# A change to a kernel

A Trainium2 kernel in raw Bass. Each change is traced through the code before it is run; then its result is given, and at the end why.

## The inputs

From the reference program:

~~~python
D_MODEL = 1024
BATCH = 1
SEQ = 256
DEPTH = 2
CHUNK = 64
QBLK = 128
HEAD_DIM = 64
NORM_EPS = 1e-6
A_HEADS = 4
A_QK_WIDTH = A_HEADS * 2 * HEAD_DIM
A_VDIM = 2 * HEAD_DIM
A_WIDTH = A_HEADS * A_VDIM
B_HEADS = 8
B_WIDTH = B_HEADS * HEAD_DIM
C_HEADS = 8
C_KV_HEADS = 2
C_GROUP = C_HEADS // C_KV_HEADS
C_WIDTH = C_HEADS * HEAD_DIM
C_KV_WIDTH = C_KV_HEADS * HEAD_DIM
WINDOW = 128
WIN_CHUNKS = WINDOW // CHUNK
D_HEADS = 8
D_WIDTH = D_HEADS * HEAD_DIM
D_LEFT_CHUNKS = 8
D_BAND = (D_LEFT_CHUNKS + 1) * CHUNK
REL_MAX = 256
REL_SIZE = REL_MAX + CHUNK
EVEN_SPLITS = (A_QK_WIDTH, A_QK_WIDTH, A_WIDTH, A_WIDTH, B_WIDTH, B_WIDTH, B_WIDTH, B_WIDTH, B_HEADS)
ODD_SPLITS = (C_WIDTH, C_KV_WIDTH, C_KV_WIDTH, C_WIDTH, D_WIDTH, D_WIDTH, D_WIDTH, D_WIDTH)
P_EVEN = sum(EVEN_SPLITS)
P_ODD = sum(ODD_SPLITS)
MIX_EVEN = A_WIDTH + B_WIDTH
MIX_ODD = C_WIDTH + D_WIDTH
N_MIXERS = 2
ROPE_THETA = 500000.0
EPS = 1e-6
A_HEADS_2 = 16
A_KV_HEADS = 4
A_HEAD_DIM = 64
B_V = 64
def setup_inputs(seed=0):
    out = dict(first_inputs(seed))
    for name, value in second_inputs(seed + 1).items():
        if name != "x":
            out[name + "_2"] = value
    return out
def setup_inputs(seed=0):
    import zlib
    import numpy as np
    out = dict(_drawn_inputs(seed))
    spreads = {}
    factors = {'a_lambda_k2': 5.091,
     'c_q_norm_g': 2.712,
     'c_sinks': 5.803,
     'd_q_norm_g': 3.039,
     'd_k_norm_g': 3.623,
     'b_q_norm_2': 8.0,
     'b_kv_norm_2': 8.0,
     'final_norm_2': 2.856}
    for name, (base, spread) in spreads.items():
        noise = np.random.default_rng([zlib.crc32(name.encode()), seed]).standard_normal(out[name].shape)
        drawn = base * np.exp(spread * noise) if base else spread * noise
        out[name] = jnp.asarray(drawn.astype(out[name].dtype))
    for name, factor in factors.items():
        out[name] = (out[name] * factor).astype(out[name].dtype)
    return out
~~~

## The kernel

This version passes the check below. Parts that the changes do not touch are left out, as marked.

~~~python
import math
from contextlib import ExitStack
import numpy as np
import concourse.bass as bass
from concourse import mybir
from concourse.alu_op_type import AluOpType as ALU
F32 = mybir.dt.float32
F32R = mybir.dt.float32r
I32 = mybir.dt.int32
ACT = mybir.ActivationFunctionType
AX = mybir.AxisListType
P = 128
SEQ = 256
T = SEQ // P
DM = 1024
KC = DM // P
HD = 64
EPS = 1e-6
MASKED = -1e30
HIDDEN = -3e38
TAKEN = -3.3e38
N_EVEN, N_ODD, N_DSA, N_MLA = 4104, 3328, 2120, 672
Q_LORA, KV_LORA, ROPE = 384, 256, 32
# ... lines 24 to 26 left out
BLOCK = 512
# ... lines 28 to 30 left out
R_LAM, R_FB, R_SINK, R_FREQ = 0, 256, 264, 272
ROW_PARAMS = R_FREQ + 24
def weight_units():
    units, first = [], {}
# ... lines 35 to 64 left out
def program(nc, w, x_in, gain_rows, row_params, positions, rel_band, final_gain, out, upto=99):
    units, first = weight_units()
    mm_after, act_after, dve_after, pair_of = [], [], [], []
    mm = act_n = dve_n = blocks = 0
    block_evacs = []
    for _, kind, _, _, _, _, parts in units:
# ... lines 71 to 85 left out
        matrix, _, row, kc, c, n, _ = units[u]
        return w[matrix][row * P:(row + kc) * P, c:c + n].rearrange("(k p) n -> p k n", p=P)
    ctx = ExitStack()
    with ctx:
        def sb(name, shape, dt=F32):
            return ctx.enter_context(nc.sbuf_tensor(name, shape, dt))
        def sem(name):
            return ctx.enter_context(nc.semaphore(name))
        x = sb("x", [P, T, DM])
        raw = [sb(f"raw{i}", [P, 4096]) for i in range(2)]
        w_hi = [sb(f"w_hi{i}", [P, 4096], F32R) for i in range(2)]
        w_lo = [sb(f"w_lo{i}", [P, 4096], F32R) for i in range(2)]
        h_hi = sb("h_hi", [P, KC, SEQ], F32R)
        h_lo = sb("h_lo", [P, KC, SEQ], F32R)
        mix = sb("mix", [P, T, DM])
# ... lines 101 to 117 left out
        R_WIDTH = [2, 32, 8, 2, 20, 2, 2, 2, 4, 2, 2, 32, 32]
        ms = [sb(f"ms{i}", [P, n]) for i, n in enumerate(R_WIDTH)]
        rstd = [sb(f"rstd{i}", [P, n]) for i, n in enumerate(R_WIDTH)]
# ... lines 121 to 123 left out
        both = ExitStack()
        with both:
            def sa(name, shape, dt=F32):
                return both.enter_context(nc.sbuf_tensor(name, shape, dt))
# ... lines 128 to 146 left out
        with mlpb:
            def sm(name, shape, dt=F32):
                return mlpb.enter_context(nc.sbuf_tensor(name, shape, dt))
# ... lines 150 to 154 left out
        bank = [ctx.enter_context(nc.psum_tensor(f"bank{i}", [P, BLOCK], F32)) for i in range(8)]
# ... lines 156 to 159 left out
        hi_split, lo_split = sem("hi_split"), sem("lo_split")
        mm_done, evac_act, evac_dve = sem("mm_done"), sem("evac_act"), sem("evac_dve")
# ... lines 162 to 166 left out
        turned, hi_turned, lo_turned = sem("turned"), sem("hi_turned"), sem("lo_turned")
        x_ready, mix_ready = sem("x_ready"), sem("mix_ready")
# ... lines 169 to 173 left out
        relu_done, sq_done, u_hi_done, u_lo_done = sem("relu_done"), sem("sq_done"), sem("u_hi_done"), sem("u_lo_done")
# ... lines 175 to 187 left out
        TURNS = {"even": (8, gcols, G_EVEN), "even_mix": (8, g_mix, 0), "odd": (8, gcols, G_ODD), "odd_mix": (8, 0.5, 0),
                 "dsa": (8, gcols, G_DSA), "dsa_mix": (8, None, 0), "mlp0": (8, gcols, G_MLP0), "mla": (8, gcols, G_MLA),
                 "latent": (5, gcols, G_QL), "mla_mix": (8, None, 0), "mlp1": (8, gcols, G_MLP1)}
        turn_base, n = {}, 0
        for name, (chunks, _, _) in TURNS.items():
# ... lines 193 to 200 stand in the diff
        z_odd = z[:, 0:T * N_ODD].rearrange("p (t n) -> p t n", t=T)
        z_dsa = z[:, 0:T * N_DSA].rearrange("p (t n) -> p t n", t=T)
        z_mla = tab[:, 0:T * N_MLA].rearrange("p (t n) -> p t n", t=T)
        q_full = z[:, 0:T * Q_UP].rearrange("p (t n) -> p t n", t=T)
# ... lines 205 to 216 left out
        def wait_from(e, s, value):
            if not isinstance(value, int) or value > 0:
                e.wait_ge(s, value)
        def load_unit(e, u, i=None, per=0):
            matrix, kind, row, kc, c, n, _ = units[u]
# ... lines 222 to 236 left out
        def split_hi(e, u, i=None, per=0):
            if u >= len(units):
                return
            slot, size = u % 2, units[u][3] * units[u][5]
            if i is None:
                e.wait_ge(raw_loaded[slot], 16 * (u // 2 + 1))
                if u >= 2:
                    e.wait_ge(mm_done, mm_after[u - 2])
            else:
                e.wait_ge(raw_loaded[slot], i * (8 * per) + 16 * (u // 2 + 1))
                e.wait_ge(mm_done, i * (mm_after[u - 2 + per] - mm_after[u - 2]) + mm_after[u - 2])
            e.activation(w_hi[slot][:, 0:size], raw[slot][:, 0:size], ACT.Copy).then_inc(hi_split, 1)
        def split_lo_half(e, u, half):
            slot, size = u % 2, units[u][3] * units[u][5] // 2
            cols = slice(half * size, (half + 1) * size)
            e.wait_ge(hi_split, u + 1)
            ins = e.tensor_tensor(w_lo[slot][:, cols], raw[slot][:, cols], w_hi[slot][:, cols].bitcast(F32), ALU.subtract)
            if half:
                ins.then_inc(lo_split, 1)
        def split_lo(e, u, i=None, per=0):
            if u >= len(units):
                return
            slot, size = u % 2, units[u][3] * units[u][5]
            e.wait_ge(hi_split, u + 1 if i is None else i * per + (u + 1))
            e.tensor_tensor(w_lo[slot][:, 0:size], raw[slot][:, 0:size], w_hi[slot][:, 0:size].bitcast(F32),
                            ALU.subtract).then_inc(lo_split, 1)
# ... lines 263 to 266 left out
        def turn_pe(e, name, src, c0=0, c1=None):
            chunks = TURNS[name][0]
            for c in range(c0, chunks if c1 is None else c1):
                for t in range(T):
                    last = e.transpose(bank[4 + c // 2][:, (c % 2) * SEQ + t * P:(c % 2) * SEQ + (t + 1) * P],
                                       src[:, t, c * P:(c + 1) * P], ident[:, :])
                if c % 2 or c == chunks - 1:
                    last.then_inc(turned, 1)
        def x_mm_done(name):
            return mm_after[first[{"odd": "even_out", "dsa": "odd_out", "mlp0": "dsa_out", "mlp1": "mla_out"}[name]] + 1]
        def turn_act(e, name):
            chunks, gain, g0 = TURNS[name]
            if X_READY.get(name, (None,))[0] is evac_dve:
                e.wait_ge(mm_done, x_mm_done(name))
            for c in range(chunks):
                if c % 2 == 0:
                    e.wait_ge(turned, turn_base[name] + c // 2 + 1)
                scale = turn_scale(gain, g0 + c)
# ... lines 285 to 293 stand in the diff
                ins = e.scalar_tensor_tensor(out=h_lo[:, c, :], in0=bank[4 + c // 2][:, (c % 2) * SEQ:(c % 2 + 1) * SEQ],
                                             scalar=scale, in1=h_hi[:, c, :].bitcast(F32), op0=ALU.mult, op1=ALU.subtract)
                if c % 2 or c == chunks - 1:
                    ins.then_inc(lo_turned, 1)
        def wait_turned(e, name):
            e.wait_ge(lo_turned, turn_base[name] + (TURNS[name][0] + 1) // 2)
        def unit_pe(e, u, i=None, per=0, chunk0=0, fresh=None):
            _, kind, _, kc, _, n, parts = units[u]
            slot = u % 2
            hi = w_hi[slot][:, 0:kc * n].rearrange("p (k n) -> p k n", k=kc)
            lo = w_lo[slot][:, 0:kc * n].rearrange("p (k n) -> p k n", k=kc)
            e.wait_ge(lo_split, u + 1 if i is None else i * per + (u + 1))
            for b, (c0, cn) in enumerate(parts):
                j = pair_of[u] + b
                if j >= 2:
                    a, d = block_evacs[j - 2]
                    if i is None:
                        wait_from(e, evac_act, a)
                        wait_from(e, evac_dve, d)
                    else:
                        a1, d1 = block_evacs[j - 2 + per]
                        assert a1 - a in (0, per) and d1 - d == per
                        e.wait_ge(evac_act, i * per + a)
                        e.wait_ge(evac_dve, i * per + d)
                for t in range(T):
                    dst = bank[2 * (j % 2) + t][:, 0:cn]
                    for k in range(kc):
                        if fresh and t == 0 and b == 0:
                            e.wait_ge(lo_turned, turn_base[fresh] + (chunk0 + k) // 2 + 1)
                        h, l = h_hi[:, chunk0 + k, t * P:(t + 1) * P], h_lo[:, chunk0 + k, t * P:(t + 1) * P]
                        e.matmul(dst, h, hi[:, k, c0:c0 + cn], start=(k == 0), stop=False)
# ... lines 325 to 330 stand in the diff
            lo = w_lo[u % 2][:, 0:KC * n].rearrange("p (k n) -> p k n", k=KC)
            if e0 == 0:
                e.wait_ge(lo_split, u + 1)
                a, d = block_evacs[j - 2]
                wait_from(e, evac_act, a)
                wait_from(e, evac_dve, d)
            for piece in range(e0, e1):
                t = piece // 4
                dst = bank[2 * (j % 2) + t][:, 0:n]
                for k in range(2 * (piece % 4), 2 * (piece % 4) + 2):
# ... lines 341 to 343 left out
                    last = e.matmul(dst, l, hi[:, k, :], start=False, stop=(k == KC - 1))
            if e1 == 8:
                last.then_inc(mm_done, 1)
# ... lines 347 to 349 left out
        def unit_z_act(e, u, dst, scale, i=None, per=0):
            for b, (c0, cn) in enumerate(units[u][6]):
                j = pair_of[u] + b
                e.wait_ge(mm_done, mm_value(u, b, i, per))
                c = units[u][4] + c0 if i is None else i * (per * units[u][5]) + (units[u][4] + c0)
                e.activation(dst[:, 0, bass.ds(c, cn)], bank[2 * (j % 2)][:, 0:cn], ACT.Copy, scale=scale).then_inc(evac_act, 1)
        def unit_z_dve(e, u, dst, scale, i=None, per=0):
            for b, (c0, cn) in enumerate(units[u][6]):
                j = pair_of[u] + b
                e.wait_ge(mm_done, mm_value(u, b, i, per))
                c = units[u][4] + c0 if i is None else i * (per * units[u][5]) + (units[u][4] + c0)
                e.tensor_scalar(dst[:, 1, bass.ds(c, cn)], bank[2 * (j % 2) + 1][:, 0:cn], scale, None, ALU.mult).then_inc(evac_dve, 1)
        def unit_x_dve(e, u):
            j, c = pair_of[u], units[u][4]
# ... lines 364 to 369 stand in the diff
            def after(self, ins):
                ins.then_inc(self.s, 1)
                self.n += 1
                self.e.wait_ge(self.s, self.n)
        def x_squares_act(e, r):
            for t in range(T):
                ins = e.activation(mix[:, t, :], x[:, t, :], ACT.Square, scale=DM ** -0.5, accum_out=ms[r][:, t:t + 1])
            ins.then_inc(ms_ready[r], 1)
        def guess_act(e, order, r, count=1):
# ... lines 379 to 381 left out
            e.activation(rstd[r][:, :], r_log[:, 0:n], ACT.Exp, scale=-0.5).then_inc(guess_ready[r], 1)
# ... lines 383 to 433 left out
        def scores_pe(e, g, p, mla=False):
# ... lines 435 to 483 left out
        def turn_probs_pe(e, g, p, ready, value, comps=2):
# ... lines 485 to 497 left out
        def attend_pe(e, g, p, value, width=HD, comps=2):
# ... lines 499 to 560 left out
        def static_out(kind, i):
            if kind == "B":
                v = mix[:, :, 512 + 128 * i:640 + 128 * i].rearrange("p t (c d) -> p c t d", c=2)
            elif kind == "C":
                v = mix[:, :, 0:512].rearrange("p t (c s) -> p c t s", c=2)[:, :, :, 64 * i:64 * i + 64]
            else:
                v = mix[:, :, 512 + 128 * i:640 + 128 * i].rearrange("p t (c d) -> p c t d", c=2)
            return v
# ... lines 569 to 576 stand in the diff
            while at < end:
                stop = min(end, (at // 8 + 1) * 8)
                pieces.append((FIRST_FILL[kinds] + at // 8, at % 8, at % 8 + stop - at))
                at = stop
            return pieces
        def slot_ends(kinds, n, which):
            return [u for u, _, e1 in slot_pieces(kinds, n, which) if e1 == 8]
# ... lines 584 to 589 left out
        def _(sp):
            sp.dma_start(mix[0:GAIN_ROWS, 0, 0:P], gain_rows).then_inc(rows_loaded, 16)
# ... lines 592 to 637 left out
        def _(pool):
# ... lines 639 to 719 left out
            for p in range(2):
                kbuf = ks_mla[p].rearrange("p (c t d) -> p c t d", c=2, t=T)
                for c in range(2):
                    ins = pool.tensor_copy(kbuf[:, c, :, HD:96], z_mla[:, :, 640:672])
            ins.then_inc(kr_staged, 1)
            pool.wait_ge(evac_act, act_after[first["kv_up"]])
            pool.wait_ge(evac_dve, dve_after[first["kv_up"]])
            def stage_latent(g, p, i):
                stage_wait_pool(pool, g)
                for buf, full, step, n in ((qs_mla[p], q_full, 96, 96), (ks_mla[p], kv_full, 128, 64)):
                    dst = buf.rearrange("p (c t d) -> p c t d", c=2, t=T)[:, :, :, 0:n]
                    src = full[:, :, bass.ds(i * (2 * step), 2 * step)].rearrange("p t (c s) -> p c t s", c=2)[:, :, :, 0:n]
                    last = pool.tensor_copy(dst, src)
                last.then_inc(staged, 1)
# ... lines 734 to 737 left out
        def _(pe):
            pe.wait_ge(consts, 1)
            pe.wait_ge(rows_loaded, 16)
            pe.transpose(bank[0][:, 0:GAIN_ROWS], mix[0:GAIN_ROWS, 0, 0:P], ident[0:GAIN_ROWS, 0:GAIN_ROWS]).then_inc(gains_turned, 1)
            def project(u0, count, trips=0, chunk0=0, fresh=None):
                if trips:
                    with pe.Fori(0, trips) as i:
                        for j in range(2):
                            unit_pe(pe, u0 + j, i, 2, chunk0)
# ... lines 747 to 762 stand in the diff
                    if kind == "A":
                        turn_probs_pe(pe, g, g % 2, diff_done, g + 1, comps=1)
                    else:
                        turn_probs_pe(pe, g, g % 2, probs_done, g + 1)
# ... lines 767 to 783 left out
                    fill(n, 1)
                name, g = {"AB": "even_mix", "CD": "odd_mix"}[kinds], pairs[-1][2]
                layer = 1 if kinds == "AB" else 2
                pe.wait_ge(first_gated, layer)
# ... lines 788 to 798 stand in the diff
            pe.wait_ge(even_tables, 4)
            for t in range(T):
                for s in range(t + 1):
                    last = pe.matmul(bank[1][:, 256 + 8 * t:264 + 8 * t], upper[:, s, t * P:(t + 1) * P], logf[:, 3, s, :],
                                     start=(s == 0), stop=(s == t))
            last.then_inc(cum_done, 1)
            for h in range(8):
                for s in range(T):
                    last = pe.matmul(bank[4 + h // 2][:, (h % 2) * SEQ:(h % 2 + 1) * SEQ], qkT[s][:, h * P:(h + 1) * P],
                                     upper[:, s, :], start=(s == 0), stop=(s == 1))
            last.then_inc(cum_done, 1)
            unit_eighths_pe(pe, 2, 0, 4)
            pe.wait_ge(cum_ready, 1)
            unit_eighths_pe(pe, 2, 4, 8)
# ... lines 813 to 834 stand in the diff
            for i in range(4):
                for t in range(T):
                    pe.transpose(bank[4 + i // 2][:, (i % 2) * SEQ + t * P:(i % 2) * SEQ + (t + 1) * P],
                                 z_dsa[:, t, 1536 + P * i:1536 + P * (i + 1)], ident[:, :])
            pe.wait_ge(ki_staged, 1)
            for t in range(T):
                last = pe.transpose(bank[6][:, t * P:(t + 1) * P], ks[0][:, t * P:(t + 1) * P], ident[:, :])
            last.then_inc(index_turned, 1)
            unit_eighths_pe(pe, u + 2, 4, 8)
            def logits(heads):
                for h in heads:
# ... lines 846 to 850 left out
                    pe.matmul(bank[4 + h % 4][:, 256:384], q[:, 0:P], k[:, 0:P], start=True, stop=True).then_inc(logits_done, 1)
# ... lines 852 to 881 left out
            turn_pe(pe, "dsa_mix", mix)
            project(first["dsa_out"], 2, fresh="dsa_mix")
            if upto < 4:
# ... lines 885 to 891 stand in the diff
                    lo = w_lo[slot][:, :].rearrange("p (k n) -> p k n", k=KC)
                    pe.wait_ge(lo_split, v + 1 if i is None else i * 4 + (v + 1))
                    relus = 2 * FF_BLOCKS * m + 2 * (b - 1)
# ... lines 895 to 903 stand in the diff
                            pe.matmul(dst, wh, h_lo[:, k, :], start=False, stop=False)
                            last = pe.matmul(dst, wl, h_hi[:, k, :], start=False, stop=(k == KC - 1))
                        if f % 2:
                            last.then_inc(mm_done, 1)
                def down(v, b, i=None, begins=False, ends=False):
                    slot = v % 2
                    hi = w_hi[slot][:, :].rearrange("p (k n) -> p k n", k=4)
                    lo = w_lo[slot][:, :].rearrange("p (k n) -> p k n", k=4)
                    pe.wait_ge(lo_split, v + 1 if i is None else i * 4 + (v + 1))
                    blocks_done = 2 * FF_BLOCKS * m + 2 * (b + 1)
                    pe.wait_ge(u_lo_done, blocks_done if i is None else i * 4 + blocks_done)
                    for c in range(4):
                        for t in range(T):
                            uh, ul = u_hi[b % 2][:, c, t * P:(t + 1) * P], u_lo[b % 2][:, c, t * P:(t + 1) * P]
                            for half in range(2):
# ... lines 919 to 923 left out
                                last = pe.matmul(dst, ul, hi[:, c, cols], start=False, stop=z_, skip_group_check=True)
                    last.then_inc(mm_done, 1)
# ... lines 926 to 935 left out
                up(u + 13, 7)
                down(u + 14, 6)
                down(u + 15, 7, ends=True)
# ... lines 939 to 946 stand in the diff
            turn_pe(pe, "latent", z_mla)
            project(u, 2, fresh="latent")
            wait_turned(pe, "latent")
            project(first["kv_up"], 1, chunk0=Q_LORA // P)
# ... lines 951 to 959 left out
        def _(act):
# ... lines 961 to 963 left out
            def project(u0, count, dst, scale, trips=0):
                if trips:
                    with act.Fori(0, trips) as i:
                        for j in range(2):
                            split_hi(act, u0 + j + 1, i, 2)
                            unit_z_act(act, u0 + j, dst, scale, i, 2)
                else:
                    for j in range(count):
                        split_hi(act, u0 + j + 1)
                        unit_z_act(act, u0 + j, dst, scale)
            def project_x(u0):
                for j in range(2):
                    split_hi(act, u0 + j + 1)
            def first_unit(name, r, u, dst):
                turn_act(act, name)
                split_hi(act, u + 1)
                act.wait_ge(*X_READY[name])
# ... lines 981 to 983 left out
                unit_z_act(act, u, dst, rstd[r][:, 0:1])
            def static_attention(kinds, scales):
                pairs = static_pairs(kinds)
# ... lines 987 to 999 stand in the diff
                        pt_evac_act(act, g, g % 2)
# ... lines 1001 to 1006 stand in the diff
                act.activation(mix[:, :, at:at + n], v[:, :, c0:c0 + n], ACT.Square, scale=HD ** -0.5).then_inc(squares_ready, 1)
            def tanh_act(kinds, half):
                v, spots = (z_even, ((1536, 0), (3584, 2048))) if kinds == "AB" else (z_odd, ((768, 0), (2816, 1280)))
                unit = FIRST_FILL[kinds] + (3, 4)[half] - (kinds == "CD")
                src, to = spots[half]
                act.wait_ge(evac_act, act_after[unit])
                act.wait_ge(evac_dve, dve_after[unit])
                act.activation(v[:, :, to:to + 512], v[:, :, src:src + 512], ACT.Tanh, scale=0.5)\
                    .then_inc((tanh_first, tanh_second)[half], 1)
            def beside_act(kinds, n):
                if kinds == "AB":
# ... lines 1018 to 1023 left out
                    if n == 4:
                        act.wait_ge(heads_out, PAIRS["A"] + 4)
                        act.activation(z_even[:, :, 512:1024], mix[:, :, 0:512], ACT.Square, scale=P ** -0.5).then_inc(squares_ready, 1)
# ... lines 1027 to 1111 left out
            def mlp(m):
                r, u = (6, 9)[m], first[f"mlp{m}"]
                turn_act(act, f"mlp{m}")
                act.wait_ge(*X_READY[f"mlp{m}"])
                x_squares_act(act, r)
                guess_act(act, order, r)
                def up(v, b, i=None):
# ... lines 1119 to 1125 stand in the diff
                        act.activation(u_hi[b % 2][:, 2 * j:2 * j + 2, :], sq[j][:, :].rearrange("p (f q) -> p f q", f=2),
                                       ACT.Copy).then_inc(u_hi_done, 1)
                up(u, 0)
                up(u + 1, 1)
                split_hi(act, u + 3)
# ... lines 1131 to 1145 left out
            act.wait_ge(evac_dve, dve_after[first["q_up"] - 1])
            act.wait_ge(evac_act, act_after[first["q_up"] - 1])
            turn_act(act, "latent")
            split_hi(act, first["q_up"] + 1)
            for t in range(T):
                act.activation(mix[:, t, 0:Q_LORA], z_mla[:, t, 0:Q_LORA], ACT.Square, scale=Q_LORA ** -0.5,
                               accum_out=ms[8][:, t:t + 1])
                ins = act.activation(mix[:, t, Q_LORA:640], z_mla[:, t, Q_LORA:640], ACT.Square, scale=KV_LORA ** -0.5,
# ... lines 1154 to 1166 left out
            act.wait_ge(*X_READY["final"])
# ... lines 1168 to 1170 left out
        def _(dve):
            order = Order(dve, dve_order)
            dve.wait_ge(gains_turned, 1)
            dve.tensor_copy(gcols[:, :], bank[0][:, 0:GAIN_ROWS]).then_inc(gains_ready, 1)
            dve.wait_ge(gains_ready, 1)
            dve.tensor_scalar(g_mix[:, 0:4], gcols[:, G_SUB:G_SUB + 1].to_broadcast([P, 4]), 0.5 * (1.0 - LAM_INIT), None, ALU.mult)
            for j in range(4):
                ins = dve.tensor_scalar(g_qk[:, j:j + 1], gcols[:, G_HEAD + 2 * j:G_HEAD + 2 * j + 1],
                                        gcols[:, G_HEAD + 2 * j + 1:G_HEAD + 2 * j + 2], HD ** -0.5, ALU.mult, ALU.mult)
            ins.then_inc(gains_ready, 1)
            split_lo(dve, 0)
            def project(u0, count, dst, scale, trips=0):
                if trips:
                    with dve.Fori(0, trips) as i:
                        for j in range(2):
                            split_lo(dve, u0 + j + 1, i, 2)
                            unit_z_dve(dve, u0 + j, dst, scale, i, 2)
                else:
# ... lines 1189 to 1200 stand in the diff
                unit_z_dve(dve, u, dst, rstd[r][:, 1:2])
            def static_attention(kinds):
                pairs = static_pairs(kinds)
                def maxima(kind, i, g):
# ... lines 1205 to 1208 left out
                def difference(i, g):
# ... lines 1210 to 1213 left out
                    for t, cols in ((1, slice(0, 256)), (0, slice(256, 384))):
                        ins = dve.tensor_scalar(sc[p][1][:, cols], sc[p][1][:, cols], inv_sum[p][:, 2 + t:3 + t], None, ALU.mult)
                    order.after(ins)
                    for t, cols in ((1, slice(0, 256)), (0, slice(256, 384))):
                        ins = dve.scalar_tensor_tensor(out=sc[p][0][:, cols], in0=sc[p][0][:, cols], scalar=inv_sum[p][:, t:t + 1],
                                                       in1=sc[p][1][:, cols], op0=ALU.mult, op1=ALU.add)
                    ins.then_inc(diff_done, 1)
# ... lines 1221 to 1233 left out
                        return
                    heads_out_dve(dve, g, p, static_out(kind, i))
                dst, r = (z_even, 0) if kinds == "AB" else (z_odd, 3)
                for n, (kind, i, g) in enumerate(pairs):
# ... lines 1238 to 1259 stand in the diff
                dve.wait_ge(tanh_second, 1 if kinds == "AB" else 2)
                order.after(dve.scalar_tensor_tensor(out=th, in0=th, scalar=1.0, in1=v[:, :, g0:g0 + 512],
                                                     op0=ALU.add, op1=ALU.mult))
                dve.tensor_tensor(mix[:, :, 512:768], mix[:, :, 512:768], th[:, :, 0:256], ALU.mult).then_inc(mix_ready, 1)
                out(*pairs[-1])
                dve.wait_ge(heads_out, pairs[-1][2] + 1)
                dve.tensor_tensor(mix[:, :, 768:1024], mix[:, :, 768:1024], th[:, :, 256:512], ALU.mult).then_inc(mix_ready, 1)
# ... lines 1267 to 1270 left out
            def beside_dve(kinds, n, late):
                at = (kinds, n, late)
                if at == ("AB", 2, 1):
                    group_sums(11, 0, mix[:, :, 512:1024], 8, HD, 3).then_inc(squares_read, 1)
                if at == ("AB", 2, 1):
                    group_sums(11, 8, mix[:, :, 512:1024], 8, HD, 4).then_inc(ms_ready[11], 1)
# ... lines 1277 to 1290 left out
            for j in range(2):
                ins = dve.tensor_tensor_reduce(r_tmp[:, 0:HD], rowp[:, R_LAM + 128 * j:R_LAM + 128 * j + HD],
# ... lines 1293 to 1316 left out
            for t in range(T):
                ins = dve.tensor_scalar(angle[:, t, :], rowp[:, R_FREQ:R_FREQ + 24], pos[:, t:t + 1], None, ALU.mult)
# ... lines 1319 to 1322 left out
            c1 = 6.28125
# ... lines 1324 to 1336 left out
            dve.tensor_copy(cum[:, :, :], bank[1][:, 256:272].rearrange("p (t h) -> p t h", t=T)).then_inc(cum_ready, 1)
# ... lines 1338 to 1340 left out
            def forget_biases(heads):
                for h in heads:
# ... lines 1343 to 1345 left out
                    ins = dve.scalar_tensor_tensor(out=bias_b[:, h, 256:384], in0=b[:, 0:P], scalar=cum[:, 0, h:h + 1],
# ... lines 1347 to 1351 left out
            group_sums(1, 8, mix[:, :, 512:1024], 8, HD, 2).then_inc(ms_ready[1], 1)
            forget_biases(range(5, 8)).then_inc(bias_ready, 1)
            newton_dve(dve, order, 1)
            split_lo(dve, 4)
            unit_z_dve(dve, 3, z_even, rstd[0][:, 1:2])
# ... lines 1357 to 1363 stand in the diff
            project(first["odd_in"] + 1, 1, z_odd, rstd[3][:, 1:2])
            group_sums(4, 0, mix[:, :, 0:640], 10, HD, 6).then_inc(ms_ready[4], 1)
            newton_dve(dve, order, 4)
            split_lo(dve, first["odd_in"] + 3)
            unit_z_dve(dve, first["odd_in"] + 2, z_odd, rstd[3][:, 1:2])
# ... lines 1369 to 1375 stand in the diff
            first_unit("dsa", 5, u, z_dsa)
            project(u + 1, 1, z_dsa, rstd[5][:, 1:2])
            def rope(groups):
                parts = []
                for v, f0, half, at in groups:
# ... lines 1381 to 1390 left out
                    last = dve.tensor_tensor(tmp[3], a, sin, ALU.mult)
                    parts.append((a, b, tmp))
                order.after(last)
                for a, b, tmp in parts:
                    dve.tensor_tensor(a, tmp[0], tmp[1], ALU.subtract)
                    last = dve.tensor_tensor(b, tmp[2], tmp[3], ALU.add)
# ... lines 1397 to 1409 left out
            def logits(heads):
                for h in heads:
                    dve.wait_ge(logits_relu, h + 1)
                    for t, cols in halves:
                        if h == 0:
                            ins = dve.tensor_scalar(score[:, cols], rl[:, 0, cols], wi[:, t, 0:1], None, ALU.mult)
                        else:
                            ins = dve.scalar_tensor_tensor(out=score[:, cols], in0=rl[:, h % 2, cols], scalar=wi[:, t, h:h + 1],
# ... lines 1418 to 1423 left out
            for t, cols in halves:
                ins = dve.scalar_tensor_tensor(out=score[:, cols], in0=chunked[:, SEQ - (cols.stop - cols.start):],
                                               scalar=HIDDEN / MASKED, in1=score[:, cols], op0=ALU.mult, op1=ALU.add)
            order.after(ins)
            for taken in range(TOPK // 8):
# ... lines 1429 to 1435 left out
                for t, cols in halves:
                    ins = dve.max(best[:, t, :], score[:, cols])
                order.after(ins)
                for t, cols in halves:
                    ins = dve.match_replace(score[:, cols], best[:, t, :], score[:, cols], TAKEN)
# ... lines 1441 to 1463 left out
            def sparse_out(i):
                return mix[:, :, :].rearrange("p t (c s) -> p c t s", c=2)[:, :, :, bass.ds(i * HD, HD)]
            def latent_out(i):
# ... lines 1467 to 1478 stand in the diff
                    base = 2 * FF_BLOCKS * m + 2 * b
                    if base > 0:
                        dve.wait_ge(u_lo_done, base if i is None else i * 4 + base)
                    for j in range(2):
                        dve.wait_ge(relu_done, base + j + 1 if i is None else i * 4 + (base + j + 1))
                        dve.tensor_tensor(sq[j][:, :], relu[j][:, :], relu[j][:, :], ALU.mult).then_inc(sq_done, 1)
                    for j in range(2):
                        dve.wait_ge(u_hi_done, base + j + 1 if i is None else i * 4 + (base + j + 1))
# ... lines 1487 to 1493 left out
                with dve.Fori(0, 2) as i:
                    up(u + 5, 3, i)
                    split_lo(dve, u + 7, i, 4)
                    up(u + 7, 4, i)
                    split_lo(dve, u + 9, i, 4)
                up(u + 13, 7)
                split_lo(dve, u + 15)
# ... lines 1501 to 1512 stand in the diff
            first_unit("mla", 7, first["mla_in_rest"], z_mla)
            project(first["mla_in"], 1, z_mla, rstd[7][:, 1:2])
            turn_dve(dve, "latent")
            u = first["q_up"]
            split_lo(dve, u + 1)
# ... lines 1518 to 1526 left out
            unit_z_dve(dve, u + 1, q_full, rstd[8][:, 1:2])
            evacuated(u + 1)
            rope([(q_rope[:, :, 8:16, :], 8, 16, 1024)]).then_inc(mla_roped, 1)
# ... lines 1530 to 1536 stand in the diff
            newton_dve(dve, order, 10)
            dve.wait_ge(rstd_ready[10], 1)
            dve.wait_ge(final_loaded, 16)
            for t in range(T):
                dve.scalar_tensor_tensor(out=mix[:, t, :], in0=x[:, t, :], scalar=rstd[10][:, t:t + 1], in1=g_final[:, :],
# ... lines 1542 to 1573 left out
~~~

## The check

Each version is built for the chip and then run in the instruction-level simulator with its race detector on. The run must end, and the outputs must be finite and agree with the reference within bounds. A version can fail by a data race, a semaphore race, a deadlock, NaN or inf, wrong values, a read of memory that it has not written, or a refusal by the build. The simulator fills memory that was never written with NaN and refuses most reads of bytes that still belong to an earlier tile.

## Change 1, to the kernel above

~~~diff
--- before.py
+++ after.py
@@ -193,8 +193,8 @@
             turn_base[name] = n
             n += (chunks + 1) // 2
         X_READY = {"even": (x_loaded, 32), "odd": (evac_dve, dve_after[first["even_out"] + 1]), "dsa": (evac_dve, dve_after[first["odd_out"] + 1]),
-                   "mlp0": (evac_dve, dve_after[first["dsa_out"] + 1]), "mla": (x_ready, 1),
-                   "mlp1": (evac_dve, dve_after[first["mla_out"] + 1]), "final": (x_ready, 2)}
+                   "mlp0": (evac_dve, dve_after[first["dsa_out"] + 1]), "mla": (x_ready, 2),
+                   "mlp1": (evac_dve, dve_after[first["mla_out"] + 1]), "final": (x_ready, 4)}
         STATS = {"A": 1, "B": 11, "C": 4, "D": 12}
         PAIRS = {"A": 0, "B": 4, "C": 8, "D": 12, "S": 16, "L": 24}
         z_even = z[:, 0:T * N_EVEN].rearrange("p (t n) -> p t n", t=T)
@@ -285,9 +285,9 @@
                 ins = e.activation(h_hi[:, c, :], bank[4 + c // 2][:, (c % 2) * SEQ:(c % 2 + 1) * SEQ], ACT.Copy, scale=scale)
                 if c % 2 or c == chunks - 1:
                     ins.then_inc(hi_turned, 1)
-        def turn_dve(e, name):
+        def turn_dve(e, name, c0=0, c1=None):
             chunks, gain, g0 = TURNS[name]
-            for c in range(chunks):
+            for c in range(c0, chunks if c1 is None else c1):
                 if c % 2 == 0:
                     e.wait_ge(hi_turned, turn_base[name] + c // 2 + 1)
                 scale = turn_scale(gain, g0 + c)
@@ -325,6 +325,28 @@
                         e.matmul(dst, h, lo[:, k, c0:c0 + cn], start=False, stop=False)
                         last = e.matmul(dst, l, hi[:, k, c0:c0 + cn], start=False, stop=(k == kc - 1))
                 last.then_inc(mm_done, 1)
+        def first_unit_pe(e, u, name, turn_rest):
+            n, j = units[u][5], pair_of[u]
+            hi = w_hi[u % 2][:, 0:KC * n].rearrange("p (k n) -> p k n", k=KC)
+            lo = w_lo[u % 2][:, 0:KC * n].rearrange("p (k n) -> p k n", k=KC)
+            e.wait_ge(lo_split, u + 1)
+            if j >= 2:
+                a, d = block_evacs[j - 2]
+                wait_from(e, evac_act, a)
+                wait_from(e, evac_dve, d)
+            for half in range(2):
+                if half:
+                    turn_rest()
+                for t in range(T):
+                    dst = bank[2 * (j % 2) + t][:, 0:n]
+                    for k in range(4 * half, 4 * half + 4):
+                        if t == 0:
+                            e.wait_ge(lo_turned, turn_base[name] + k // 2 + 1)
+                        h, l = h_hi[:, k, t * P:(t + 1) * P], h_lo[:, k, t * P:(t + 1) * P]
+                        e.matmul(dst, h, hi[:, k, :], start=(k == 0), stop=False)
+                        e.matmul(dst, h, lo[:, k, :], start=False, stop=False)
+                        last = e.matmul(dst, l, hi[:, k, :], start=False, stop=(k == KC - 1))
+            last.then_inc(mm_done, 1)
         def unit_eighths_pe(e, u, e0, e1):
             n, j = units[u][5], pair_of[u]
             hi = w_hi[u % 2][:, 0:KC * n].rearrange("p (k n) -> p k n", k=KC)
@@ -364,6 +386,8 @@
             e.wait_ge(mm_done, mm_after[u])
             e.tensor_tensor(x[:, 0, c:c + BLOCK], bank[2 * (j % 2)][:, :], x[:, 0, c:c + BLOCK], ALU.add)
             e.tensor_tensor(x[:, 1, c:c + BLOCK], bank[2 * (j % 2) + 1][:, :], x[:, 1, c:c + BLOCK], ALU.add).then_inc(evac_dve, 1)
+        def up_bank(m, b, j):
+            return bank[2 * ((pair_of[first[f"mlp{m}"] - 1] + 1 + b) % 2) + j]
         class Order:
             def __init__(self, e, s):
                 self.e, self.s, self.n = e, s, 0
@@ -569,8 +593,9 @@
         def static_pairs(kinds):
             return [(k, i, PAIRS[k] + i) for k in kinds for i in range(4)]
         FIRST_FILL = {"AB": first["even_in"] + 4, "CD": first["odd_in"] + 3}
-        SLOTS = {"AB": [(4, 2)] * 4 + [(3, 1)] * 3 + [(4, 0)], "CD": [(3, 1)] * 7 + [(4, 0)]}
-        SPLITS = {"AB": {0: 1, 2: 2, 3: 3, 4: 4, 6: 5}, "CD": {0: 1, 2: 2, 4: 3, 6: 4}}
+        SLOTS = {"AB": [(4, 2), (4, 1), (4, 2), (5, 2)] + [(3, 1)] * 3 + [(4, 0)], "CD": [(3, 1)] * 7 + [(4, 0)]}
+        SPLITS = {"AB": {0: 1, 1: 2, 3: 3, 4: 4, 6: 5}, "CD": {0: 1, 2: 2, 4: 3, 6: 4}}
+        LATE = {"AB": (1, 3), "CD": (2,)}
         def slot_pieces(kinds, n, which):
             at = sum(sum(s) for s in SLOTS[kinds][:n]) + (SLOTS[kinds][n][0] if which else 0)
             end, pieces = at + SLOTS[kinds][n][which], []
@@ -747,16 +772,13 @@
                 else:
                     for j in range(count):
                         unit_pe(pe, u0 + j, chunk0=chunk0, fresh=None if j else fresh)
-            def turn_x(e, name):
+            def turn_x(name, half):
                 s, value = X_READY[name]
-                if s is evac_dve:
-                    e.wait_ge(s, value - 1)
-                    turn_pe(e, name, x, 0, 4)
-                    e.wait_ge(s, value)
-                    turn_pe(e, name, x, 4, 8)
-                else:
-                    e.wait_ge(s, value)
-                    turn_pe(e, name, x)
+                pe.wait_ge(s, value - (1 - half) if name != "even" else value)
+                turn_pe(pe, name, x, 4 * half, 4 * half + 4)
+            def first_from_x(u, name):
+                turn_x(name, 0)
+                first_unit_pe(pe, u, name, lambda: turn_x(name, 1))
             def static_attention(kinds):
                 pairs = static_pairs(kinds)
                 def turn_probs(kind, i, g):
@@ -788,11 +810,14 @@
                 turn_pe(pe, name, mix, 0, 2)
                 attend(*pairs[-1])
                 turn_pe(pe, name, mix, 2, 4)
-                pe.wait_ge(mix_ready, 2 * layer - 1)
-                turn_pe(pe, name, mix, 4, 6)
-                pe.wait_ge(mix_ready, 2 * layer)
-                turn_pe(pe, name, mix, 6, 8)
-            turn_x(pe, "even")
+                def turn_rest():
+                    pe.wait_ge(mix_ready, 2 * layer - 1)
+                    turn_pe(pe, name, mix, 4, 6)
+                    pe.wait_ge(mix_ready, 2 * layer)
+                    turn_pe(pe, name, mix, 6, 8)
+                first_unit_pe(pe, FIRST_FILL[kinds] + len(SPLITS[kinds]), name, turn_rest)
+            turn_x("even", 0)
+            turn_x("even", 1)
             unit_pe(pe, 0, fresh="even")
             unit_pe(pe, 1)
             pe.wait_ge(forget_ready, 1)
@@ -813,22 +838,18 @@
             unit_pe(pe, 3)
             pe.wait_ge(bias_ready, 1)
             static_attention("AB")
-            unit_pe(pe, first["even_out"], fresh="even_mix")
             unit_pe(pe, first["even_out"] + 1)
             if upto < 2:
                 return
-            turn_x(pe, "odd")
-            unit_pe(pe, first["odd_in"], fresh="odd")
+            first_from_x(first["odd_in"], "odd")
             unit_pe(pe, first["odd_in"] + 1)
             unit_pe(pe, first["odd_in"] + 2)
             static_attention("CD")
-            unit_pe(pe, first["odd_out"], fresh="odd_mix")
             unit_pe(pe, first["odd_out"] + 1)
             if upto < 3:
                 return
-            turn_x(pe, "dsa")
             u = first["dsa_in"]
-            project(u, 1, fresh="dsa")
+            first_from_x(u, "dsa")
             project(u + 1, 1)
             unit_eighths_pe(pe, u + 2, 0, 4)
             pe.wait_ge(roped, 1)
@@ -885,7 +906,7 @@
                 return
             def mlp(m):
                 name, u = f"mlp{m}", first[f"mlp{m}"]
-                turn_x(pe, name)
+                turn_x(name, 0)
                 def up(v, b, i=None):
                     slot = v % 2
                     hi = w_hi[slot][:, :].rearrange("p (k n) -> p k n", k=KC)
@@ -895,9 +916,11 @@
                     if i is not None or b >= 2:
                         pe.wait_ge(relu_done, relus if i is None else i * 4 + relus)
                     for f in range(4):
-                        dst = bank[2 * (b % 2) + f // 2][:, (f % 2) * SEQ:(f % 2 + 1) * SEQ]
+                        dst = up_bank(m, b, f // 2)[:, (f % 2) * SEQ:(f % 2 + 1) * SEQ]
                         for k in range(KC):
                             if b == 0 and f == 0:
+                                if k == 4:
+                                    turn_x(name, 1)
                                 pe.wait_ge(lo_turned, turn_base[name] + k // 2 + 1)
                             wh, wl = hi[:, k, f * P:(f + 1) * P], lo[:, k, f * P:(f + 1) * P]
                             pe.matmul(dst, wh, h_hi[:, k, :], start=(k == 0), stop=False)
@@ -939,8 +962,8 @@
             mlp(0)
             if upto < 5:
                 return
-            turn_x(pe, "mla")
-            project(first["mla_in_rest"], 2, fresh="mla")
+            first_from_x(first["mla_in_rest"], "mla")
+            project(first["mla_in"], 1)
             u = first["q_up"]
             pe.wait_ge(evac_act, act_after[u - 1])
             pe.wait_ge(evac_dve, dve_after[u - 1])
@@ -987,13 +1010,13 @@
                 dst, r = (z_even, 0) if kinds == "AB" else (z_odd, 3)
                 qk_evac_act(act, pairs[0][2], 0, scales(pairs[0][0]))
                 for n, (kind, i, g) in enumerate(pairs):
-                    if n in SPLITS[kinds]:
+                    if n in SPLITS[kinds] and n not in LATE[kinds]:
                         split_hi(act, FIRST_FILL[kinds] + SPLITS[kinds][n])
                     probs_act(act, g, g % 2, sink=kind == "C")
                     for u in slot_ends(kinds, n, 0):
                         unit_z_act(act, u, dst, rstd[r][:, 0:1])
-                    if n == len(pairs) - 1:
-                        tanh_act(kinds, 1)
+                    if n in LATE[kinds]:
+                        split_hi(act, FIRST_FILL[kinds] + SPLITS[kinds][n])
                     if n + 1 < len(pairs):
                         qk_evac_act(act, g + 1, (g + 1) % 2, scales(pairs[n + 1][0]))
                     if kind != "A":
@@ -1001,6 +1024,7 @@
                     for u in slot_ends(kinds, n, 1):
                         unit_z_act(act, u, dst, rstd[r][:, 0:1])
                     beside_act(kinds, n)
+                tanh_act(kinds, 1)
             def squares_act(v, c0, n, unit, at):
                 act.wait_ge(evac_act, act_after[unit])
                 act.wait_ge(evac_dve, dve_after[unit])
@@ -1119,7 +1143,7 @@
                     split_hi(act, v + 1, i, 4)
                     for j in range(2):
                         act.wait_ge(mm_done, mm_value(v, j, i, 4))
-                        act.activation(relu[j][:, :], bank[2 * (b % 2) + j][:, :], ACT.Relu).then_inc(relu_done, 1)
+                        act.activation(relu[j][:, :], up_bank(m, b, j)[:, :], ACT.Relu).then_inc(relu_done, 1)
                     for j in range(2):
                         done = 2 * FF_BLOCKS * m + 2 * b + j + 1
                         act.wait_ge(sq_done, done if i is None else i * 4 + done)
@@ -1189,12 +1213,14 @@
                     for j in range(count):
                         split_lo(dve, u0 + j + 1)
                         unit_z_dve(dve, u0 + j, dst, scale)
-            def project_x(u0):
-                for j in range(2):
-                    split_lo(dve, u0 + j + 1)
-                    unit_x_dve(dve, u0 + j)
+            def project_x(u0, next_turn):
+                split_lo(dve, u0 + 1)
+                unit_x_dve(dve, u0)
+                split_lo(dve, u0 + 2)
+                turn_dve(dve, next_turn, 0, 4)
+                unit_x_dve(dve, u0 + 1)
             def first_unit(name, r, u, dst):
-                turn_dve(dve, name)
+                turn_dve(dve, name, 4 if X_READY[name][0] is evac_dve else 0, 8)
                 split_lo(dve, u + 1)
                 newton_dve(dve, order, r)
                 dve.wait_ge(rstd_ready[r], 1)
@@ -1238,22 +1264,21 @@
                     maxima(kind, i, g)
                     if n:
                         out(*pairs[n - 1])
-                    late = None
-                    if n in SPLITS[kinds]:
-                        u = FIRST_FILL[kinds] + SPLITS[kinds][n]
+                    u = FIRST_FILL[kinds] + SPLITS[kinds].get(n, 0)
+                    early = n in SPLITS[kinds] and n not in LATE[kinds]
+                    if early:
                         split_lo_half(dve, u, 0)
-                        if any(u == v and e0 == 0 for v, e0, _ in slot_pieces(kinds, n, 1)):
-                            split_lo_half(dve, u, 1)
-                        else:
-                            late = u
-                    for u in slot_ends(kinds, n, 0):
-                        unit_z_dve(dve, u, dst, rstd[r][:, 1:2])
+                    for v in slot_ends(kinds, n, 0):
+                        unit_z_dve(dve, v, dst, rstd[r][:, 1:2])
                     beside_dve(kinds, n, 0)
                     probs_out(kind, i, g)
-                    if late is not None:
-                        split_lo_half(dve, late, 1)
-                    for u in slot_ends(kinds, n, 1):
-                        unit_z_dve(dve, u, dst, rstd[r][:, 1:2])
+                    if early:
+                        split_lo_half(dve, u, 1)
+                    for v in slot_ends(kinds, n, 1):
+                        unit_z_dve(dve, v, dst, rstd[r][:, 1:2])
+                    if n in LATE[kinds]:
+                        split_lo_half(dve, u, 0)
+                        split_lo_half(dve, u, 1)
                     beside_dve(kinds, n, 1)
                 v, th0, g0 = (z_even, 2048, 3584) if kinds == "AB" else (z_odd, 1280, 2816)
                 th = v[:, :, th0:th0 + 512]
@@ -1357,7 +1382,7 @@
             dve.wait_ge(lam_ready, 1)
             static_attention("AB")
             turn_dve(dve, "even_mix")
-            project_x(first["even_out"])
+            project_x(first["even_out"], "odd")
             if upto < 2:
                 return
             first_unit("odd", 3, first["odd_in"], z_odd)
@@ -1369,7 +1394,7 @@
             dve.wait_ge(tables, 9)
             static_attention("CD")
             turn_dve(dve, "odd_mix")
-            project_x(first["odd_out"])
+            project_x(first["odd_out"], "dsa")
             if upto < 3:
                 return
             u = first["dsa_in"]
@@ -1467,12 +1492,12 @@
                 return mix[:, :, bass.ds(i * P, P)].rearrange("p t (c d) -> p c t d", c=2)
             looped_attention(PAIRS["S"], [(bias_s[:, 0:256], bias_s[:, 256:384])] * 2, 1.0, sparse_out)
             turn_dve(dve, "dsa_mix")
-            project_x(first["dsa_out"])
+            project_x(first["dsa_out"], "mlp0")
             if upto < 4:
                 return
             def mlp(m):
                 r, u = (6, 9)[m], first[f"mlp{m}"]
-                turn_dve(dve, f"mlp{m}")
+                turn_dve(dve, f"mlp{m}", 4, 8)
                 newton_dve(dve, order, r, square=rstd_sq[m][:, :])
                 def up(v, b, i=None):
                     split_lo(dve, v + 1, i, 4)
@@ -1501,12 +1526,12 @@
                 split_lo(dve, u + 16)
                 dve.wait_ge(mm_done, mm_after[u + 15])
                 dve.wait_ge(rstd_ready[r], 1)
-                for t in range(T):
-                    for half in range(2):
+                for half in range(2):
+                    for t in range(T):
                         cols = slice(half * BLOCK, (half + 1) * BLOCK)
                         ins = dve.scalar_tensor_tensor(out=x[:, t, cols], in0=bank[4 + 2 * t + half][:, :],
                                                        scalar=rstd_sq[m][:, t:t + 1], in1=x[:, t, cols], op0=ALU.mult, op1=ALU.add)
-                ins.then_inc(x_ready, 1)
+                    ins.then_inc(x_ready, 1)
             mlp(0)
             if upto < 5:
                 return
@@ -1530,7 +1555,7 @@
             project(first["kv_up"], 1, kv_full, rstd[8][:, 3:4])
             looped_attention(PAIRS["L"], [(chunked[:, :], chunked[:, P:])] * 2, 96 ** -0.5, latent_out)
             turn_dve(dve, "mla_mix")
-            project_x(first["mla_out"])
+            project_x(first["mla_out"], "mlp1")
             if upto < 6:
                 return
             mlp(1)
~~~

### Trace

1. The diff, hunk by hunk:
   - `X_READY`: "mla" becomes `(x_ready, 2)` and "final" becomes `(x_ready, 4)`.
   - `turn_dve` takes `c0`, `c1`.
   - New `first_unit_pe`: banks 0-3, `lo_split`, `lo_turned`, `mm_done`, with `turn_rest` between its halves.
   - New `up_bank(m, b, j)`.
   - `SLOTS`, `SPLITS`, `LATE` for pairs AB and CD.
   - PE `turn_x(name, half)` and `first_from_x`; the mix turns of chunks 4-7 move into `first_unit_pe`.
   - PE main line: calls for even, odd, dsa, mlp and mla.
   - ACT and DVE: late splits, `tanh_act` after the loop, `relu` reading `up_bank`.
   - DVE `project_x(u0, next_turn)`: turns chunks 0-3 early.
   - DVE mlp tail: loops swapped, `x_ready` incremented once per `half`.

2. Slots for AB. Pieces before n=4 sum to 6+5+6+7 = 24, as before (4 times 6), and the total stays 40, five units of eight.
   - First trip, n=0, covers 0-6. n=1 covers 6-10, then 10-11, so fill unit 0 ends in n=1, part 0.
   - n=2 covers 11-15, then 15-17, so unit 1 ends in part 1 and unit 2 begins there. n=3 covers 17-22, then 22-24, ending unit 2.
   - n=4 begins unit 3; n=6 begins unit 4; n=7 ends it at 40.

   Split 2 at n=1 waits on `mm_after` of unit 0, which is finished in part 0 of the same n. Split 3 at n=3 waits on unit 1, finished in n=2. Split 4 at n=4 waits on unit 2, and split 5 at n=6 on unit 3, which ends in n=5. Every split comes before its unit's first piece. `len(SPLITS)` is 5 for AB and 4 for CD; CD totals 7·4+4 = 32, four units. `first_unit_pe` therefore takes the unit after the last fill.

3. Can the early mix turn stall? `first_unit_pe` waits for `lo_split` of the output unit, split at n=6. Half 0 waits `lo_turned` for chunks 0-3, which PE turned before the call. `turn_rest` then waits on `mix_ready`, which DVE raises once after `tanh_second` and again after `out(*pairs[-1])`. `tanh_act(kinds, 1)` now follows the last `pt_evac_act`, whose input comes from the last probabilities, earlier in DVE's order than the tanh wait. No printed wait points backwards.

   The previous blocks' evacuations are still covered by `block_evacs[j - 2]`.

4. The x turns for odd, dsa, mlp0 and mlp1. PE waits `value - 1` on `evac_dve`, turns chunks 0-3 into banks 4 and 5, then waits `value` for chunks 4-7 in banks 6 and 7. DVE does `unit_x_dve(dve, u0)`, `split_lo(dve, u0 + 2)`, `turn_dve(dve, next_turn, 0, 4)`, `unit_x_dve(dve, u0 + 1)`.
   - Does DVE deadlock? The turn needs `hi_turned`, hence ACT's `turn_act`, which waits `x_mm_done(name)`, the matmuls of `u0+1`. PE issued those before `turn_x(name, 0)`, and they do not need the second evacuation.
   - Is `h_lo` overwritten while `u0+1` reads it? `hi_turned` follows that same `mm_done` wait, so no.
   - `split_lo(u0+2)` needs ACT's `split_hi(u0+2)`, which waits only for unit `u0`'s matmuls. Closed.
   - The x columns are complete: unit `u0` delivers one block of 512 for both t, which is chunks 0-3.

   For these names the output projection's accumulators are in banks 0-3, separate from the turn's banks 4-7.

5. `up_bank`. With J the last output block, b=0 uses pair (J+1)%2, the pair that `value - 1` shows evacuated. b=1 uses J's pair, after `turn_x(name, 1)` inside b=0 waited for `value`. b=2 and on are guarded by `relu_done`. ACT reads through the same function. The looped blocks keep parity because each trip advances b by 2. Closed.

6. The mla turn, where the accumulators differ. DVE's tail is now:
   `for half in range(2): for t in range(T): ... in0=bank[4 + 2 * t + half][:, :] ... ins.then_inc(x_ready, 1)`.
   Banks by trip: half 0 reads bank 4 (t=0) and bank 6 (t=1), then `x_ready` becomes 1. Half 1 reads bank 5 (t=0) and bank 7 (t=1), then `x_ready` becomes 2. In mlp(1) the values are 3 and 4, which agrees with "final" at 4.

7. What does PE write after `x_ready` is 1? `first_from_x(first["mla_in_rest"], "mla")` calls `turn_x("mla", 0)`. The wait is `pe.wait_ge(s, value - (1 - half) if name != "even" else value)`, that is `x_ready >= 1`. Then `turn_pe(pe, name, x, 0, 4)` transposes into `bank[4 + c // 2]`: c=0,1 write bank 4 and c=2,3 write bank 5. Bank 4 was read in half 0, so it is free. Bank 5 is read by DVE only in half 1, t=0, after the increment PE waited for.

8. Does another wait order those two on bank 5? Between chunk 1 and chunk 2 `turn_pe` has no wait. ACT's `turn_act` comes after `turned`, so it holds nothing back on PE, and the earlier `lo_split` or `mm_done` waits say nothing about DVE's half 1. In the old text the sole increment came after all four reads, so all banks were covered. The new one covers banks 4 and 6 only.

   PE's transpose write of bank 5 and DVE's read of it therefore share all partitions with nothing ordering them. The Trainium skill's PSUM page says that a TensorE write and a VectorE access to one bank and quadrant at once is a collision, with no arbitration. It could also overwrite the MLP's down sum before it is added into `x`. Chunks 4-7, in banks 6 and 7, wait for 2, so bank 7 is safe.

9. Other effects on the mla path. The x columns for chunks 0-3 are 0-511, finished by half 0 for both t, so the SBUF operand is sound. `turn_dve` for "mla" starts at 0, since `x_ready is evac_dve` is false, so its increments of `lo_turned` are whole. ACT waits through `X_READY["mla"]`, now 2, before reading all of x. Only bank 5 is exposed.

10. Weighing. The slot, split and semaphore counts close, and no cycle appears. The bank 5 overlap stands on every schedule as an unordered pair, and the race detector should report it when mla begins, before values can be compared. Wrong values would be only a later consequence. The forecast is a data race.

Verdict before the run: it fails with a data race (chance of passing: 3 in 100).

### Result

The version failed with a data race.

~~~text
PsumBankConflict: PSUM bank conflict (core 0): PE WRITE(bank5) and the earlier DVE READ(bank5) both use PSUM bank 5, partitions 0-31, and nothing orders them: the earlier instruction is DVE instruction #683 and engine PE is only synchronized with DVE instructions through #682.
Prior Instruction I-7479 : DVE TensorScalarPtr out=[dt.float32@x_set+512:[[2048, 128], [1, 512]]] in=[dt.float32@bank5_set:[[512, 128], [1, 512]], dt.float32@rstd_sq0_set:[[2, 128], [1, 1]], dt.float32@x_set+512:[[2048, 128], [1, 512]]] op0=AluOpType.mult reverse0=False op1=AluOpType.add reverse1=False apply_transpose=False is_tensor_scalar_addr=False is_scalar_tensor_tensor=True is_tensor_tensor_scan=False negate_second_output=False 
Current Instruction I-3701 :  PE Matmult out=[dt.float32@bank5_set:[[512, 128], [1, 128]]] in=[dt.float32@ident_set:[[128, 128], [1, 128]], dt.float32@x_set+256:[[2048, 128], [1, 128]]] start_tensor_calc=True stop_tensor_calc=True is_transpose=True tile_size=(128, 128) tile_position=(0, 0) 
~~~

## Trying a fix

Steps 6 to 8 found this fault. PE's I-3701 transposes `x_set+256`, chunk 2, into bank 5 after `x_ready` is 1, which covers DVE only through #682. I-7479, DVE #683, is the half 1 read of bank 5. Chunks 2 and 3 have to wait for `value`; chunks 0 and 1 may stay early.

~~~diff
--- before.py
+++ after.py
@@ -776,5 +776,10 @@
                 s, value = X_READY[name]
                 pe.wait_ge(s, value - (1 - half) if name != "even" else value)
-                turn_pe(pe, name, x, 4 * half, 4 * half + 4)
+                if s is x_ready and half == 0:
+                    turn_pe(pe, name, x, 0, 2)
+                    pe.wait_ge(s, value)
+                    turn_pe(pe, name, x, 2, 4)
+                else:
+                    turn_pe(pe, name, x, 4 * half, 4 * half + 4)
             def first_from_x(u, name):
                 turn_x(name, 0)
~~~

Bank 4 is read before `x_ready` reaches 1, and banks 5 to 7 before it reaches 2, so each bank is free when its transposes start. `turned` still rises once per chunk pair. DVE's tail needs nothing from this turn, so the added wait closes no cycle. The second increment follows the counted one on DVE. What remains is a later fault that the stop at mla hid, in mla, the latent attention or mlp1; none shows in the printed lines. Chance of passing: 88 in 100.

The patched version passed the check.

The run confirms that the added wait removes the conflict and that the rest of the change passes the check; the patched version was not run on a chip. The patch cures the fault. It orders slightly more than bank 5 needs, since `value` also covers the read of bank 7, and it gives up overlapping chunks 2-3 with half 1. Chunks 0-1 stay early. The printed lines show no other place to mend.

## Why change 1 failed

A PE write and a DVE read that use the same PSUM bank and 32-partition quadrant must be ordered, one before the other. Here the read has to come first, because the transpose replaces the sums that it takes. The rule comes from the message and the Trainium skill's PSUM page. Before the change, one increment after all four reads protected these lines. A chip would be harmed too (not run): by that page an overlap raises `PSUM_COLLISION` and spoils reads, and an early transpose would replace down sums not yet added to `x`.

The trace in hindsight. The forecast was right, by the real cause. Steps 6 to 8 decided it and hold: the banks of each half, the wait of 1 against the writes, and the absence of another wait between chunks 1 and 2.

The slot sums recount as 6+5+6+7 = 24 and 40 in all. The result settles that PE had no indirect ordering with the half 1 read of bank 5. The patched version has the same slots, splits and `up_bank`, so the check accepts those. Step 3 leans in part on attention code left out of the print, and step 5 on looped MLP calls partly left out. Step 4 says that `split_hi(u0+2)` waits only for unit `u0`'s matmuls; the printed `split_hi` also waits on `raw_loaded`, whose loading code is partly left out, and the verdict did not turn on it. The trace named no second fault, and the patched version's run shows none.

To carry over. When one completion signal is split so that a consumer can start early, check both what the consumer reads and which PSUM banks it writes: each earlier read of such a bank, in the quadrants written, must be ordered before the write, by the increment that the consumer waits for or by another wait.
